# A change to a kernel

A Trainium2 kernel in Tile. Each change is traced through the code before it is run; then its result is given, and at the end why.

## The inputs

From the reference program:

~~~python
D_MODEL = 2048
BATCH = 1
SEQ = 512
DEPTH = 1
DEC_BATCH = 8
DEC_SEQ = 8
PAST_LEN = 4096
PAGE_SIZE = 128
CONV_WIDTH = D_MODEL // 4
CONV_K = 3
ATT_WIDTH = D_MODEL // 4
ATT_HEADS_PER_GROUP = 4
ATT_HEAD_DIM = ATT_WIDTH // ATT_HEADS_PER_GROUP
DIL_GROUPS = ((128, 1), (512, 4), (2048, 16))
N_DIL = len(DIL_GROUPS)
N_ATT_HEADS = N_DIL * ATT_HEADS_PER_GROUP
POOL_WIDTH = D_MODEL - CONV_WIDTH - ATT_WIDTH
POOL_WINDOWS = (2, 4, 8, 16)
POOL_GROUP = POOL_WIDTH // len(POOL_WINDOWS)
POOL_BUF = max(POOL_WINDOWS) - 1
A_COLS = 3 * CONV_WIDTH
B_COLS = N_DIL * 3 * ATT_WIDTH
IN_COLS = A_COLS + B_COLS + POOL_WIDTH
D_FF = ((8 * D_MODEL // 3 + 127) // 128) * 128
FFN_CONV_K = 3
RMS_EPS = 1e-6
kernel_name = "hymba_conv_dilattn_pool_decoder_step"
_drawn_inputs = setup_inputs
def setup_inputs(seed: int = 0) -> dict:
    key = jax.random.key(seed)
    ks = jax.random.split(key, 24)
    f32 = jnp.float32
    def nrm(k, shape, s):
        return jax.random.normal(k, shape, f32) * s
    hh, dh = ATT_HEADS_PER_GROUP, ATT_HEAD_DIM
    return {
        "x_prompt": nrm(ks[0], (BATCH, SEQ, D_MODEL), 1.0),
        "x_sample": nrm(ks[1], (DEC_BATCH, DEC_SEQ, D_MODEL), 1.0),
        "cache_kv_w128": nrm(ks[2], (DEPTH, DEC_BATCH, min(DIL_GROUPS[0][0], PAST_LEN), 2, hh, dh), 1.0),
        "cache_kv_w512": nrm(ks[3], (DEPTH, DEC_BATCH, min(DIL_GROUPS[1][0], PAST_LEN), 2, hh, dh), 1.0),
        "cache_kv_w2048": nrm(ks[4], (DEPTH, DEC_BATCH, min(DIL_GROUPS[2][0], PAST_LEN), 2, hh, dh), 1.0),
        "state_conv_a": nrm(ks[5], (DEPTH, DEC_BATCH, CONV_K - 1, CONV_WIDTH), 1.0),
        "state_pool": nrm(ks[6], (DEPTH, DEC_BATCH, POOL_BUF, POOL_WIDTH), 1.0),
        "state_ffn_conv": nrm(ks[7], (DEPTH, DEC_BATCH, FFN_CONV_K - 1, D_FF), 1.0),
        "norm1": 1.0 + nrm(ks[8], (DEPTH, D_MODEL), 0.05),
        "w_in": nrm(ks[9], (DEPTH, D_MODEL, IN_COLS), D_MODEL ** -0.5),
        "conv_a_w": nrm(ks[10], (DEPTH, CONV_K, CONV_WIDTH), CONV_K ** -0.5),
        "w_out": nrm(ks[11], (DEPTH, D_MODEL, D_MODEL), D_MODEL ** -0.5),
        "pool_w": nrm(ks[12], (DEPTH, len(POOL_WINDOWS), POOL_GROUP, POOL_GROUP), POOL_GROUP ** -0.5),
        "pool_scale": 1.0 + nrm(ks[13], (DEPTH, POOL_WIDTH), 0.1),
        "norm2": 1.0 + nrm(ks[14], (DEPTH, D_MODEL), 0.05),
        "w_gate": nrm(ks[15], (DEPTH, D_MODEL, D_FF), D_MODEL ** -0.5),
        "w_up": nrm(ks[16], (DEPTH, D_MODEL, D_FF), D_MODEL ** -0.5),
        "ffn_conv_w": nrm(ks[17], (DEPTH, FFN_CONV_K, D_FF), FFN_CONV_K ** -0.5),
        "w_down": nrm(ks[18], (DEPTH, D_FF, D_MODEL), D_FF ** -0.5),
        "final_norm": 1.0 + nrm(ks[19], (D_MODEL,), 0.05),
    }
def setup_inputs(seed=0):
    import zlib
    import numpy as np
    out = dict(_drawn_inputs(seed))
    spreads = {}
    factors = {}
    for name, (base, spread) in spreads.items():
        noise = np.random.default_rng([zlib.crc32(name.encode()), seed]).standard_normal(out[name].shape)
        drawn = base * np.exp(spread * noise) if base else spread * noise
        out[name] = __import__('jax').numpy.asarray(drawn.astype(out[name].dtype))
    for name, factor in factors.items():
        out[name] = (out[name] * factor).astype(out[name].dtype)
    return out
~~~

## The kernel

This version passes the check below. Parts that the changes do not touch are left out, as marked.

~~~python
import math
from contextlib import ExitStack
import numpy as np
import concourse.bass as bass
import concourse.tile as tile
from concourse import mybir
from concourse.masks import make_identity
from concourse._compat import with_exitstack
F32 = mybir.dt.float32
F32R = mybir.dt.float32r
AF = mybir.ActivationFunctionType
ALU = mybir.AluOpType
AX = mybir.AxisListType
P = 128
D = 2048
KD = D // P
NP = 512
NB = 8
NT = 8
HALF = 288
TOK = 2 * HALF
DFF = 5504
NF = DFF // P
EPS = 1e-6
ATT0 = 1536
POOL0 = 6144
DILS = ((128, 1), (512, 4), (2048, 16))
POOLW = (2, 4, 8, 16)
EA = 2 + NP + NB * 10
EC = 15 + NP + NB * 23
# ... lines 31 to 36 stand in the diff
    c = np.zeros((P, C_END), np.float32)
    p = np.arange(P)
    r, ii = p // 32, p % 32
    q = (4 * ii + r)[:, None]
    d = q + 128 - np.arange(256)[None, :]
    c[:, C_G0:C_G0 + 256] = np.where((d >= 0) & (d <= 128), d * gs[0], FAR)
    step = ii[:, None] + 96 - np.arange(224)[None, :]
    c[:, C_G12:C_G12 + 224] = np.where(step >= 0, 4 * step * gs[1], FAR)
    c[:, C_G12 + 224:C_G12 + 448] = np.where((step >= 0) & (step % 4 == 0), 4 * step * gs[2], FAR)
# ... lines 46 to 53 left out
    for g, (_, dil) in enumerate(DILS):
# ... lines 55 to 57 left out
    c[0:64, C_S:C_S + 576] = ds
    c[:, C_F:C_F + 32] = (p % 32)[:, None] == np.arange(32)[None, :]
    c[:, C_R:C_R + 16] = 1.0 / (np.arange(16) + 1.0)
    return c
@with_exitstack
def decoder_step(ctx: ExitStack, tc, I, O):
    nc = tc.nc
    dma = nc.sync.dma_start
    PS = bass.MemoryType.PSUM
    cp = ctx.enter_context(tc.tile_pool(name="const", bufs=1))
    sl = ctx.enter_context(tc.tile_pool(name="slots", bufs=1))
# ... lines 69 to 83 stand in the diff
    def eslot_raw(tag, n):
        return sl.tile([P, n], F32, tag=tag, bufs=SLOT_BUFS[tag], name=nm(tag))
# ... lines 86 to 103 stand in the diff
        nc.vector.tensor_sub(lo[:, :n], dst, hi[:, :n].bitcast(F32))
        return hi, lo
    def wunit(w, k0, nk, c0):
        return wload(w[k0 * P:(k0 + nk) * P, c0:c0 + P].rearrange("(k p) c -> p k c", p=P), nk * P,
                     (("p (k c) -> p k c",), dict(k=nk)))
    def mm3(acc, wh, wl, xt, first, last):
        for h in range(2):
            xh = xt[:, 0, h * HALF:(h + 1) * HALF]
            xl = xt[:, 1, h * HALF:(h + 1) * HALF]
            o = acc[:, h, :HALF]
            nc.tensor.matmul(o, wh, xh, start=first, stop=False)
            nc.tensor.matmul(o, wh, xl, start=False, stop=False)
            nc.tensor.matmul(o, wl, xh, start=False, stop=last)
    def project(w, c0, xs, order):
        acc = acc_tile()
# ... lines 119 to 128 stand in the diff
            nc.scalar.activation(dst[0], src, AF.Copy)
            nc.vector.tensor_sub(dst[1], src, dst[0].bitcast(F32))
        else:
            nc.scalar.activation(dst[0], src, AF.Copy, scale=scale)
            nc.vector.scalar_tensor_tensor(dst[1], src, scale, dst[0].bitcast(F32),
                                           op0=ALU.mult, op1=ALU.subtract)
    def rsqrt(mk, ss, out):
        v, t = mk(), mk()
        nc.vector.tensor_scalar(v, ss, 1.0 / D, EPS, op0=ALU.mult, op1=ALU.add)
# ... lines 138 to 143 left out
    def prm(t):
        return t[:, 0:NP]
    def smp(t):
        return t[:, NP:TOK]
    def smp_bt(t):
        return t[:, NP:TOK].rearrange("p (b t) -> p b t", b=NB)
    def halves(t):
        return t.rearrange("p (h t) -> p h t", h=2)
# ... lines 152 to 155 left out
    with tc.tile_pool(name="ph0", bufs=1) as p0:
# ... lines 157 to 171 left out
        pv = ps_tile()
# ... lines 173 to 177 left out
        for c in range(4):
            if c:
                load_x(c)
            for kk in range(4):
                k = c * 4 + kk
                xt = slot("xs")
                xr = p0.tile([P, TOK], F32, tag="xr", bufs=3, name=nm("xr"))
                for js in ((0, 1, 2), (3, 4)):
                    pt = ps_tile()
# ... lines 187 to 211 left out
        for j in range(5):
            n = P if j < 4 else 64
            pt = ps_tile()
            src = r1p[:, j:j + 1] if j < 4 else r1s
            nc.tensor.transpose(pt[:, :n], src.to_broadcast([n, P]), ident[:n, :n])
            nc.vector.tensor_copy(rstd1[:, j * P:j * P + n], pt[:, :n])
    allk = list(range(KD))
    y_d = [dp.tile([P, TOK], F32, name=f"yd{k}") for k in range(KD)]
    p1 = ctx.enter_context(ExitStack())
    at = p1.enter_context(tc.tile_pool(name="att", bufs=1))
    T576 = 8
    def t576():
        return at.tile([P, TOK], F32, tag="t576", bufs=T576, name=nm("t576"))
    pm = at.tile([P, 1696], F32, name="pm")
    nc.gpsimd.memset(pm, 0.0)
    caches = [I["cache_kv_w128"][0], I["cache_kv_w512"][0], I["cache_kv_w2048"][0]]
    kvp = [O[2][0, 0], O[4][0, 0], O[6][0, 0]]
# ... lines 229 to 274 stand in the diff
                                 k[0][:, off - P + c0:off + P], start=True, stop=True, tile_position=(0, 32 * r))
            for g in (1, 2):
                for r in range(4):
                    nc.tensor.matmul(s[32 * r:32 * r + 32, 128 + g * P:128 + (g + 1) * P],
                                     q[g][:, off + r:off + P:4], class_view(k[g], r),
                                     start=True, stop=True, tile_position=(0, 32 * r))
            sb = at.tile([P, 512], F32, tag="sb", bufs=2, name=nm("sb"))
            nc.vector.scalar_tensor_tensor(sb[:, c0:256], cst[:, C_G0 + c0:C_G0 + 256], ch, s[:, c0:256],
                                           op0=ALU.mult, op1=ALU.add)
            tb = cst[:, C_G12:C_G12 + 448].rearrange("p (g x) -> p g x", g=2)[:, :, 96 - 32 * T:224 - 32 * T]
            nc.vector.scalar_tensor_tensor(sb[:, 256:].rearrange("p (g x) -> p g x", g=2), tb, ch,
                                           s[:, 256:].rearrange("p (g x) -> p g x", g=2),
                                           op0=ALU.mult, op1=ALU.add)
            mx = at.tile([P, 1], F32, tag="mx", bufs=3, name=nm("mx"))
            nc.vector.tensor_reduce(mx, sb[:, c0:], axis=AX.X, op=ALU.max, negate=True)
            l = at.tile([P, 1], F32, tag="l", bufs=3, name=nm("l"))
# ... lines 291 to 297 stand in the diff
            nc.scalar.copy(pT[:, c0:], pt[:, c0:])
            o = ps_tile()
            for a in range(c0 // P, 4):
                for r in range(4):
                    va = vn[0][:, T - 1 + a, :] if a < 2 else vn[a - 1][:, r, :]
                    nc.tensor.matmul(o[32 * r:32 * r + 32, :P], pT[:, a * P + 32 * r:a * P + 32 * r + 32], va,
                                     start=a == c0 // P, stop=a == 3, tile_position=(0, 32 * r))
            ob = at.tile([P, P], F32, tag="ob", bufs=2, name=nm("ob"))
            nc.scalar.activation(ob, o[:, :P], AF.Copy, scale=rl)
            ot = ps_tile()
# ... lines 308 to 334 stand in the diff
                        qb = eslot_raw("eq", 1024)
# ... lines 336 to 342 stand in the diff
                        qv = qb.rearrange("p (a r d) -> p a r d", r=nk, d=P)
                    else:
                        qv = qb.rearrange("p (r d) -> p r d", d=P)
# ... lines 346 to 369 stand in the diff
            nc.tensor.transpose(pc[:64, 192 + g * 64:256 + g * 64], ss[:, 384 + g * 64:448 + g * 64],
                                ident[:64, :64])
        pts = at.tile([P, 192], F32, tag="pts", bufs=1, name=nm("pts"))
# ... lines 373 to 379 stand in the diff
            for tt in range(2):
                nc.gpsimd.tensor_copy(
                    pmx[:, :, 32:164].rearrange("p b (r x) -> p b r x", x=33)[:, :, :, 4 * tt],
# ... lines 383 to 389 stand in the diff
                j = i % 4
                nc.tensor.matmul(o[32 * j:32 * j + 32, :P], lhsT, rhs, start=i < 4, stop=i >= 51,
# ... lines 392 to 490 stand in the diff
            acc = acc_tile()
            for kk in range(2):
                mm3(acc, hi[:, kk * P:(kk + 1) * P], lo[:, kk * P:(kk + 1) * P], dsl[kk], kk == 0, kk == 1)
# ... lines 494 to 551 stand in the diff
            for g, rows in ((2, 51), (1, 63), (0, 60)):
                win = DILS[g][0]
                n = win - 8
                for a in range(0, n, rows):
                    e_ = min(n, a + rows)
                    yield (kvs[g][b, a:e_].rearrange("r v h d -> (r v h d)"),
                           caches[g][b, a + 8:e_ + 8].rearrange("r v h d -> (r v h d)"))
    pieces = list(roll_pieces())
    TOTAL_STEPS = 16 + 2 * NF + 16 * len(CHUNKS)
    done = [0, 0]
# ... lines 562 to 586 stand in the diff
        nc.vector.tensor_add(halves(x), acc, halves(xr))
        sq = ssq if m == 0 else tmp()
# ... lines 589 to 599 stand in the diff
    rstd2 = tp.tile([P, TOK], F32, name="rstd2")
    ssb = tmp()
# ... lines 602 to 607 stand in the diff
    for j in range(3):
        nc.tensor.transpose(pf[:, j * NF:(j + 1) * NF], fr[:, j, :], ident[:NF, :NF])
    nc.vector.tensor_copy(fcw.rearrange("p j f -> p (j f)"), pf[:, :3 * NF])
    sf = I["state_ffn_conv"][0].rearrange("b r c -> (b r) c")
    f0 = 0
    for ci, nf in enumerate(CHUNKS):
        hn = tp.tile([P, P], F32, tag="hn", bufs=1, name=nm("hn"))
        for f in range(nf):
            dma(hn[f * 16:(f + 1) * 16, :], sf[:, (f0 + f) * P:(f0 + f + 1) * P])
        hp = ps_tile()
        nc.tensor.transpose(hp[:, :nf * 16], hn[:nf * 16, :], ident[:nf * 16, :nf * 16])
        ht = tp.tile([P, 7, 16], F32, tag="ht", bufs=2, name=nm("ht"))
        nc.scalar.copy(ht[:, :nf, :], hp[:, :nf * 16].rearrange("p (f r) -> p f r", r=16))
        nst = tp.tile([P, 7 * 18], F32, tag="nst", bufs=2, name=nm("nst"))
        acts = []
        for f in range(nf):
            ff = f0 + f
            acc = project(w_g, ff * P, h2, allk)
# ... lines 626 to 628 left out
            ev = ext_a(e)
            nc.gpsimd.tensor_copy(ev[:, :, 0:2], ht[:, f, :].rearrange("p (b r) -> p b r", b=NB))
            evac(e[:, 2:2 + NP], ev[:, :, 2:10], acc, rstd2)
            lasts = e[:, NP:NP + 90].rearrange("p (a x) -> p a x", x=10)[:, :, 0:2]
# ... lines 633 to 635 left out
            L = EA - 2
# ... lines 637 to 646 left out
            acc = project(w_u, ff * P, h2, allk)
# ... lines 648 to 653 left out
        sp = ps_tile()
        nc.tensor.transpose(sp[:18 * nf, :P], nst[:, :18 * nf], ident)
        so = tp.tile([P, P], F32, tag="so3", bufs=1, name=nm("so3"))
        nc.scalar.copy(so[:18 * nf, :], sp[:18 * nf, :P])
        cs = slice(f0 * P, (f0 + nf) * P)
        for f in range(nf):
            fs = slice((f0 + f) * P, (f0 + f + 1) * P)
            dma(O[12][0, 0][:, fs], so[2 * f:2 * f + 2, :])
            dma(O[13][0].rearrange("b r c -> (b r) c")[:, fs], so[2 * nf + 16 * f:2 * nf + 16 * f + 16, :])
        for m in range(KD):
            acc = acc_tile()
            hi, lo = wunit(w_d, f0, nf, m * P)
            for f in range(nf):
                mm3(acc, hi[:, f * P:(f + 1) * P], lo[:, f * P:(f + 1) * P], acts[f], f == 0, f == nf - 1)
            nc.vector.tensor_add(halves(x1[m]), acc[:, :, :HALF], halves(x1[m]))
# ... lines 669 to 675 stand in the diff
        dma(gb[c], I["final_norm"][c * 1024:(c + 1) * 1024].partition_broadcast(P))
    yp, ys = O[0][0], O[1].rearrange("b t d -> (b t) d")
    for j in range(5):
        n = P if j < 4 else 64
        outs = [sl.tile([P, 1024], F32, tag="xs", bufs=16, name=nm("fo")) for _ in range(2)]
        sq4 = tp.tile([P, 4], F32, tag="sq4", bufs=2, name=nm("sq4"))
        for c in range(4):
            pt = ps_tile()
            for a in range(4):
                x = x1[c * 4 + a]
                src = x[:, j * P:(j + 1) * P] if j < 4 else smp(x)
# ... lines 687 to 697 left out
        dst = yp[j * P:(j + 1) * P] if j < 4 else ys
# ... lines 699 to 705 left out
         (1, 1, 15, 1024), (1, 8, 15, 1024), (1, 1, 2, 5504), (1, 8, 2, 5504)]
def kernel(**inputs):
    import concourse.bacc as _bacc
    from concourse.bass_utils import run_bass_kernel_spmd as _run
    nc = _bacc.Bacc("TRN2", target_bir_lowering=False, num_devices=1, dynamic_dma_scratch_size=1024)
    arrays, I, O = {}, {}, []
    for name in _INS + ["consts"]:
        a = np.ascontiguousarray(inputs[name]) if name != "consts" else shape_constants()
        arrays[f"in_{name}_dram"] = a
# ... lines 715 to 721 stand in the diff
~~~

## The check

Each version is built for the chip and then run in the instruction-level simulator with its race detector on. The run must end, and the outputs must be finite and agree with the reference within bounds. A version can fail by a data race, a semaphore race, a deadlock, NaN or inf, wrong values, a read of memory that it has not written, or a refusal by the build. The simulator fills memory that was never written with NaN and refuses most reads of bytes that still belong to an earlier tile. Tile gives a tile its slot at its first write; tiles of one tag take their slots in the order in which the code first writes them, while other ready work may be reordered; a deadlock over slots is found when the kernel is built.

## Change 1, to the kernel above

~~~diff
--- before.py
+++ after.py
@@ -31,6 +31,9 @@
 SC = 128 ** -0.5
 FAR = 1e36
 CHUNKS = (6, 6, 6, 6, 6, 6, 5, 2)
+RATE_MAIN = (2.4, 3.0)
+RATE_TAIL = (3.0, 3.5)
+HEAD_MIX = (0, 3, 3)
 C_G0, C_G12, C_S, C_F, C_R, C_END = 0, 256, 704, 1280, 1312, 1328
 def shape_constants():
     gs = [2.0 ** (-8.0 * (4 * g + 1) / 12.0) for g in range(3)]
@@ -69,15 +72,16 @@
     wp = ctx.enter_context(tc.tile_pool(name="weights", bufs=3))
     dp = ctx.enter_context(tc.tile_pool(name="spill", bufs=1, space=bass.MemoryType.DRAM))
     pacc = ctx.enter_context(tc.tile_pool(name="pacc", bufs=2, space=PS))
-    pss = ctx.enter_context(tc.tile_pool(name="pss", bufs=4, space=PS))
+    pss = ctx.enter_context(tc.tile_pool(name="pss", bufs=1, space=PS))
     uid = [0]
     def nm(s):
         uid[0] += 1
         return f"{s}_{uid[0]}"
     def acc_tile():
         return pacc.tile([P, 2, 512], F32, tag="acc", name=nm("acc"))
-    def ps_tile():
-        return pss.tile([P, 512], F32, tag="ps", name=nm("ps"))
+    PS_BUFS = {"ps": 2, "s": 1, "pt": 1}
+    def ps_tile(tag="ps"):
+        return pss.tile([P, 512], F32, tag=tag, bufs=PS_BUFS[tag], name=nm(tag))
     SLOT_BUFS = {"xs": 16, "ek": 2, "ev": 3, "eq": 1}
     def slot(tag):
         return sl.tile([P, 2, TOK], F32R, tag=tag, bufs=SLOT_BUFS[tag], name=nm(tag))
@@ -86,18 +90,21 @@
     ident = cp.tile([P, P], F32, name="ident")
     make_identity(nc, ident)
     cst = cp.tile([P, C_END], F32, name="cst")
-    ones = cp.tile([P, P], F32, name="ones")
-    nc.gpsimd.memset(ones, 1.0)
     vec = cp.tile([P, 68], F32, name="vec")
-    fcw = cp.tile([P, 3, NF], F32, name="fcw")
     rstd1 = cp.tile([P, TOK], F32, name="rstd1")
     G1, G2, CAW, PSC = 0, 16, 32, 44
     def col(i):
         return vec[:, i:i + 1]
+    last_w = [None]
+    def dma_paced(out, in_):
+        i = dma(out, in_)
+        tc.add_manual_dep(i.ins, last_w[0].ins.name,
+                          mybir.DependencyInfo(mybir.DependencyClass.NoSync, mybir.DependencyReason.DATA),
+                          reason="paced by the weights")
     def wload(src, n, view=None):
         raw = wp.tile([P, 1024], F32, tag="wr", name=nm("wr"))
         dst = raw[:, :n]
-        dma(dst if view is None else dst.rearrange(*view[0], **view[1]), src)
+        last_w[0] = dma(dst if view is None else dst.rearrange(*view[0], **view[1]), src)
         hi = wp.tile([P, 1024], F32R, tag="wh", name=nm("wh"))
         lo = wp.tile([P, 1024], F32R, tag="wl", name=nm("wl"))
         nc.scalar.activation(hi[:, :n], dst, AF.Copy)
@@ -119,10 +126,11 @@
         n = len(order)
         for u in range(0, n, 8):
             ks = order[u:u + 8]
-            hi, lo = wunit(w, ks[0], len(ks), c0)
+            k0 = min(ks)
+            hi, lo = wunit(w, k0, len(ks), c0)
             for j, k in enumerate(ks):
-                mm3(acc, hi[:, j * P:(j + 1) * P], lo[:, j * P:(j + 1) * P], xs[k],
-                    u + j == 0, u + j == n - 1)
+                ws = slice((k - k0) * P, (k - k0 + 1) * P)
+                mm3(acc, hi[:, ws], lo[:, ws], xs[k], u + j == 0, u + j == n - 1)
         return acc[:, :, :HALF]
     def split_sb(dst, src, scale=None):
         if scale is None:
@@ -229,46 +237,37 @@
     kvs = [O[3][0], O[5][0], O[7][0]]
     def class_view(t, r):
         return t[:, r:NP:4]
-    def natural_prompt(t, g, kv, h, blocks):
+    def natural(g, h, k, v, vd):
+        for kv, t in ((0, k), (1, v)):
+            blocks = [3] if g == 0 and kv == 0 else [0, 1, 2, 3]
+            pt = ps_tile()
+            for a in blocks:
+                src = t[:, a * P:(a + 1) * P] if g == 0 else class_view(t, a)
+                nc.tensor.transpose(pt[:, a * P:(a + 1) * P], src, ident)
+            b0 = blocks[0]
+            n = at.tile([P, 4, P], F32, tag=("kn", "vn")[kv], bufs=(1, 4)[kv], name=nm("nat"))
+            nc.scalar.copy(n[:, b0:, :], pt[:, b0 * P:].rearrange("p (a d) -> p a d", d=P))
+            if g == 0:
+                dma(kvp[0][:, kv, h, :], n[:, 3, :])
+            else:
+                dma(kvp[g][:, kv, h, :].rearrange("(i r) d -> i r d", r=4), n)
         pt = ps_tile()
-        for a in blocks:
-            if g == 0:
-                src = t[:, a * P:(a + 1) * P]
-            else:
-                src = class_view(t, a)
-            nc.tensor.transpose(pt[:, a * P:(a + 1) * P], src, ident)
-        b0 = blocks[0]
-        n = at.tile([P, 4, P], F32, tag="kn" if kv == 0 else "vn", bufs=2 if kv == 0 else 4, name=nm("nat"))
-        nc.scalar.copy(n[:, b0:, :], pt[:, b0 * P:].rearrange("p (a d) -> p a d", d=P))
-        if g == 0:
-            dma(kvp[0][:, kv, h, :], n[:, 3, :])
-        else:
-            dma(kvp[g][:, kv, h, :].rearrange("(i r) d -> i r d", r=4), n)
+        nc.tensor.transpose(pt[:64, 0:P], smp(k), ident)
+        nc.tensor.transpose(pt[:64, P:2 * P], smp(v), ident)
+        ns = at.tile([64, 2 * P], F32, tag="ns", bufs=2, name=nm("ns"))
+        nc.scalar.copy(ns, pt[:64, :2 * P])
+        win = DILS[g][0]
+        for kv in range(2):
+            dma(kvs[g][:, win - 8:win, kv, h, :], ns[:, kv * P:(kv + 1) * P])
+        dma(vd[:, g, :], ns[:, P:])
         return n
-    def natural_sample(t, tag, bufs):
-        pt = ps_tile()
-        nc.tensor.transpose(pt[:64, :P], smp(t), ident)
-        n = at.tile([64, P], F32, tag=tag, bufs=bufs, name=nm(tag))
-        nc.scalar.copy(n, pt[:64, :P])
-        return n
-    def rows_out(n, g, kv, h):
-        win = DILS[g][0]
-        dma(kvs[g][:, win - 8:win, kv, h, :], n)
     qbn = [0]
-    def att_head(h, q, k, vT):
-        ch = -(2.0 ** (-8.0 * h / 12.0))
-        vn, vs = [], []
-        for g in range(3):
-            vn.append(natural_prompt(vT[g], g, 1, h, [0, 1, 2, 3]))
-            n = natural_sample(vT[g], "vns", 4)
-            rows_out(n, g, 1, h)
-            vs.append(n)
-            natural_prompt(k[g], g, 0, h, [3] if g == 0 else [0, 1, 2, 3])
-            rows_out(natural_sample(k[g], "kns", 2), g, 0, h)
-        yb = at.tile([P, TOK], F32, tag="yb", bufs=2, name=nm("yb"))
+    slope = [-(2.0 ** (-8.0 * h / 12.0)) for h in range(4)]
+    def att_prompt(h, q, k, vn, yb):
+        ch = slope[h]
         for T in range(4):
             off = T * P
-            s = ps_tile()
+            s = ps_tile("s")
             c0 = 128 if T == 0 else 0
             for r in range(4):
                 nc.tensor.matmul(s[32 * r:32 * r + 32, c0:256], q[0][:, off + r:off + P:4],
@@ -291,7 +290,7 @@
             nc.scalar.activation(sb[:, c0:], sb[:, c0:], AF.Exp, bias=mx, scale=1.0, accum_out=l)
             rl = at.tile([P, 1], F32, tag="rl", bufs=3, name=nm("rl"))
             nc.vector.reciprocal(rl, l)
-            pt = ps_tile()
+            pt = ps_tile("pt")
             for a in range(c0 // P, 4):
                 nc.tensor.transpose(pt[:, a * P:(a + 1) * P], sb[:, a * P:(a + 1) * P], ident)
             pT = at.tile([P, 512], F32, tag="pT", bufs=2, name=nm("pT"))
@@ -308,27 +307,38 @@
             nc.tensor.transpose(ot[:, :P], ob, ident)
             nc.vector.tensor_copy(yb[:, off:off + P].rearrange("p (i r) -> p r i", r=4),
                                   ot[:, :P].rearrange("p (r i) -> p r i", r=4))
-        qd = []
+    def sample_new(h, q, k):
+        sn = ps_tile()
         for g in range(3):
-            n = natural_sample(q[g], "qns", 2)
-            d = dp.tile([64, P], F32, name=nm("qd"))
-            dma(d, n)
-            qd.append(d)
-        st = at.tile([P, 3, NB, NT], F32, tag="st", bufs=1, name=nm("st"))
+            nc.tensor.matmul(sn[:64, g * 64:(g + 1) * 64], smp(q[g]), smp(k[g]), start=True, stop=True)
+        snb = at.tile([64, 192], F32, tag="snb", bufs=2, name=nm("snb"))
+        nc.vector.scalar_tensor_tensor(snb, cst[:64, C_S + 384:C_S + 576], slope[h], sn[:64, :192],
+                                       op0=ALU.mult, op1=ALU.add)
+        pt = ps_tile()
         for g in range(3):
+            nc.tensor.transpose(pt[:64, g * P:(g + 1) * P], smp(q[g]), ident)
+        qn = at.tile([64, 3 * P], F32, tag="qn", bufs=1, name=nm("qn"))
+        nc.scalar.copy(qn, pt[:64, :3 * P])
+        qd = dp.tile([64, 3, P], F32, name=nm("qd"))
+        dma(qd.rearrange("r g d -> r (g d)"), qn)
+        return snb, qd
+    def cache_rows(t, g, kv, h, b0, per):
+        ka = caches[g][b0:b0 + per, :, kv, h, :]
+        if g == 0:
+            dma_paced(t[:, :per * P].rearrange("p (b d) -> p b d", b=per), ka.rearrange("b i d -> i b d"))
+        elif g == 1:
+            for b in range(per):
+                dma_paced(t[:, b * 512:(b + 1) * 512].rearrange("p (r d) -> p r d", r=4),
+                          ka[b].rearrange("(i r) d -> i r d", r=4))
+        else:
+            dma_paced(t.rearrange("p (r d) -> p r d", r=8), ka[0].rearrange("(i r) d -> i r d", r=16)[:, 0:8, :])
+    def sample_scores(h, qd, st):
+        for g in (2, 1, 0):
             nk = (1, 4, 8)[g]
             per = 8 // nk
             for b0 in range(0, NB, per):
                 kt = eslot_raw("ek", 1024)
-                ka = caches[g][b0:b0 + per, :, 0, h, :]
-                if g == 0:
-                    dma(kt.rearrange("p (b d) -> p b d", b=8), ka.rearrange("b i d -> i b d"))
-                elif g == 1:
-                    for b in range(per):
-                        dma(kt[:, b * 512:(b + 1) * 512].rearrange("p (r d) -> p r d", r=4),
-                            ka[b].rearrange("(i r) d -> i r d", r=4))
-                else:
-                    dma(kt.rearrange("p (r d) -> p r d", r=8), ka[0].rearrange("(i r) d -> i r d", r=16)[:, 0:8, :])
+                cache_rows(kt, g, 0, h, b0, per)
                 for b in range(per):
                     qbn[0] += 1
                     if qbn[0] % 3 == 0:
@@ -336,7 +346,8 @@
                     else:
                         qb = at.tile([P, 1024], F32, tag="qb", bufs=2, name=nm("qb"))
                     bb = b0 + b
-                    dma(qb, qd[g][bb * 8:(bb + 1) * 8, :].rearrange("t d -> (t d)").partition_broadcast(P))
+                    dma_paced(qb.rearrange("p (t d) -> p t d", d=P),
+                              qd[bb * 8:(bb + 1) * 8, g, :].partition_broadcast(P))
                     kb = kt[:, b * nk * P:(b + 1) * nk * P].rearrange("p (r d) -> p r d", r=nk)
                     if nk < 8:
                         kb = kb.unsqueeze(1).to_broadcast([P, 8 // nk, nk, P])
@@ -346,24 +357,25 @@
                     nc.gpsimd.tensor_mul(qv, qv, kb)
                     nc.vector.tensor_reduce(st[:, g, bb, :], qb.rearrange("p (t d) -> p t d", d=P),
                                             axis=AX.X, op=ALU.add)
+                    yield
+    pmx = pm.rearrange("p (b x) -> p b x", x=424)
+    def sample_values(h, st, snb, vd, yb):
         sa = ps_tile()
         for g in range(3):
             nc.tensor.transpose(sa[:64, g * P:(g + 1) * P], st[:, g].rearrange("p b t -> p (b t)"), ident)
-        sn = ps_tile()
-        for g in range(3):
-            nc.tensor.matmul(sn[:64, g * 64:(g + 1) * 64], smp(q[g]), smp(k[g]),
-                             start=True, stop=True)
         ss = at.tile([64, 576], F32, tag="ss", bufs=1, name=nm("ss"))
-        nc.vector.scalar_tensor_tensor(ss[:, :384], cst[:64, C_S:C_S + 384], ch, sa[:64, :384],
+        nc.vector.scalar_tensor_tensor(ss[:, :384], cst[:64, C_S:C_S + 384], slope[h], sa[:64, :384],
                                        op0=ALU.mult, op1=ALU.add)
-        nc.vector.scalar_tensor_tensor(ss[:, 384:], cst[:64, C_S + 384:C_S + 576], ch, sn[:64, :192],
-                                       op0=ALU.mult, op1=ALU.add)
+        nc.gpsimd.tensor_copy(ss[:, 384:], snb)
         mx = at.tile([64, 1], F32, tag="mxs", bufs=2, name=nm("mx"))
         nc.vector.tensor_reduce(mx, ss, axis=AX.X, op=ALU.max, negate=True)
         l = at.tile([64, 1], F32, tag="ls", bufs=2, name=nm("l"))
         nc.scalar.activation(ss, ss, AF.Exp, bias=mx, scale=1.0, accum_out=l)
         nc.vector.reciprocal(l, l)
         nc.vector.tensor_scalar(ss, ss, l, None, op0=ALU.mult)
+        vs = at.tile([64, 3, P], F32, tag="vs", bufs=1, name=nm("vs"))
+        dma_paced(vs, vd)
+        yield
         pc = ps_tile()
         for g in range(3):
             nc.tensor.transpose(pc[:, g * 64:(g + 1) * 64], ss[:, g * P:(g + 1) * P], ident[:64, :64])
@@ -373,7 +385,6 @@
         ptn = at.tile([64, 192], F32, tag="ptn", bufs=1, name=nm("ptn"))
         nc.scalar.copy(pts, pc[:, :192])
         nc.scalar.copy(ptn, pc[:64, 192:384])
-        pmx = pm.rearrange("p (b x) -> p b x", x=424)
         for rd in range(2):
             pr = [pts[:, g * 64 + rd * 32:g * 64 + rd * 32 + 32] for g in range(3)]
             nc.gpsimd.tensor_copy(pmx[:, :, 0:8], pr[0].rearrange("p (b t) -> p b t", b=4))
@@ -383,7 +394,8 @@
                     pr[1].rearrange("p (b a r) -> p b a r", b=4, a=2)[:, :, tt, :])
             nc.gpsimd.tensor_copy(pmx[:, :, 160:424].rearrange("p b (t x) -> p b t x", x=33)[:, :, :, 0],
                                   pr[2].rearrange("p (b t) -> p b t", b=4))
-            o = ps_tile()
+            yield
+            o = ps_tile("s")
             cnt = [0]
             def pv(lhsT, rhs):
                 i = cnt[0]
@@ -392,99 +404,127 @@
                                  tile_position=(0, 32 * j), skip_group_check=True)
                 cnt[0] += 1
             for g in range(3):
-                pv(ptn[:, g * 64 + rd * 32:g * 64 + rd * 32 + 32], vs[g])
-            for g in range(3):
+                pv(ptn[:, g * 64 + rd * 32:g * 64 + rd * 32 + 32], vs[:, g, :])
+            for g in (2, 1, 0):
                 nk = (1, 4, 8)[g]
                 per = (4, 2, 1)[g]
                 base = (0, 1, 5)[g]
                 for c in range(0, 4, per):
-                    b0 = rd * 4 + c
                     vt = eslot_raw("ev", 1024)
-                    va = caches[g][b0:b0 + per, :, 1, h, :]
-                    if g == 0:
-                        dma(vt[:, :512].rearrange("p (b d) -> p b d", b=4), va.rearrange("b i d -> i b d"))
-                    elif g == 1:
-                        for b in range(per):
-                            dma(vt[:, b * 512:(b + 1) * 512].rearrange("p (r d) -> p r d", r=4),
-                                va[b].rearrange("(i r) d -> i r d", r=4))
-                    else:
-                        dma(vt.rearrange("p (r d) -> p r d", r=8),
-                            va[0].rearrange("(i r) d -> i r d", r=16)[:, 0:8, :])
+                    cache_rows(vt, g, 1, h, rd * 4 + c, per)
                     for b in range(per):
                         for r in range(nk):
                             po = (c + b) * 416 + (base + r) * 32
                             pv(pm[:, po:po + 32], vt[:, (b * nk + r) * P:(b * nk + r + 1) * P])
+                    yield
             ob = at.tile([P, P], F32, tag="ob", bufs=2, name=nm("ob"))
             nc.scalar.copy(ob, o[:, :P])
             ot = ps_tile()
             nc.tensor.matmul(ot[:, :32], ob, cst[:, C_F:C_F + 32], start=True, stop=True)
             nc.vector.tensor_copy(yb[:, NP + rd * 32:NP + rd * 32 + 32], ot[:, :32])
         dma(y_d[4 + h], yb)
+    scores, values = [], []
+    clock = [0, 0.0, 0.0]
+    hooks = {}
+    def post(delay, fn):
+        hooks.setdefault(clock[0] + delay, []).append(fn)
+    def pump(queue, due):
+        while due >= 1 and queue:
+            try:
+                next(queue[0][0])
+                due -= 1
+            except StopIteration:
+                queue.pop(0)[1]()
+        return min(due, 1.0)
+    def step(rs, rv):
+        for fn in hooks.pop(clock[0], []):
+            fn()
+        clock[1] = pump(scores, clock[1] + rs)
+        clock[2] = pump(values, clock[2] + rv)
+        clock[0] += 1
     def in_proj(c0):
         return project(w_in, c0, xk, allk)
-    for h in range(4):
-        q, k, v = [], [], []
+    def evac(prompt, sample, acc, r):
+        nc.vector.tensor_mul(prompt[:, 0:HALF], acc[:, 0, :], r[:, 0:HALF])
+        nc.vector.tensor_mul(prompt[:, HALF:NP], acc[:, 1, 0:NP - HALF], r[:, HALF:NP])
+        nc.vector.tensor_mul(sample, acc[:, 1, NP - HALF:].rearrange("p (b t) -> p b t", b=NB), smp_bt(r))
+    def head_tiles(h):
+        q, k, vn = [], [], []
+        vd = dp.tile([64, 3, P], F32, name=nm("vd"))
         for g in range(3):
-            for s, dst in enumerate((q, k, v)):
+            for s in range(3):
                 acc = in_proj(ATT0 + g * 1536 + s * 512 + h * P)
                 t = t576()
                 if s == 0:
                     nc.vector.scalar_tensor_tensor(halves(t), acc, SC, halves(rstd1), op0=ALU.mult, op1=ALU.mult)
+                    q.append(t)
                 else:
                     nc.vector.tensor_mul(halves(t), acc, halves(rstd1))
-                dst.append(t)
-        att_head(h, q, k, v)
-    def evac(prompt, sample, acc, r):
-        nc.vector.tensor_mul(prompt[:, 0:HALF], acc[:, 0, :], r[:, 0:HALF])
-        nc.vector.tensor_mul(prompt[:, HALF:NP], acc[:, 1, 0:NP - HALF], r[:, HALF:NP])
-        nc.vector.tensor_mul(sample, acc[:, 1, NP - HALF:].rearrange("p (b t) -> p b t", b=NB), smp_bt(r))
-    sp_state = I["state_pool"][0]
-    pwn = []
-    for u in range(2):
-        pwn.append(None)
+                    if s == 1:
+                        k.append(t)
+                    else:
+                        vn.append(natural(g, h, k[g], t, vd))
+                if (g, s) == (2, 2):
+                    yb = at.tile([P, TOK], F32, tag="yb", bufs=2, name=nm("yb"))
+                    att_prompt(h, q, k, vn, yb)
+                    snb, qd = sample_new(h, q, k)
+                    st = at.tile([P, 3, NB, NT], F32, tag="st", bufs=2, name=nm("st"))
+                    scores.append((sample_scores(h, qd, st),
+                                   lambda: values.append((sample_values(h, st, snb, vd, yb), lambda: None))))
+                yield
     def ext_c(t):
         return t[:, 15 + NP:].rearrange("p (b x) -> p b x", x=23)
-    sp_nat = at.tile([120, 1024], F32, tag="qb", bufs=2, name="sp_nat")
-    dma(sp_nat, sp_state.rearrange("b r c -> (b r) c"))
-    nst = at.tile([P, 8, 15], F32, name="pst_p")
+    npl = at.tile([P, 8, 15], F32, name="npl")
     pw = I["pool_w"][0]
-    for gi, w in enumerate(POOLW):
-        dsl = []
-        for c in range(2):
-            j = gi * 2 + c
-            acc = in_proj(POOL0 + j * P)
-            e = at.tile([P, EC], F32, tag="ec", bufs=3, name=nm("ec"))
-            nc.gpsimd.memset(e[:, 0:15], 0.0)
-            hp = ps_tile()
-            nc.tensor.transpose(hp[:, :120], sp_nat[:, j * P:(j + 1) * P], ident[:120, :120])
-            ev = ext_c(e)
-            nc.scalar.copy(ev[:, :, 0:15], hp[:, :120].rearrange("p (b r) -> p b r", b=NB))
-            evac(e[:, 15:15 + NP], ev[:, :, 15:23], acc, rstd1)
-            nc.gpsimd.tensor_copy(nst[:, j, :], e[:, NP:NP + 15])
-            sst = at.tile([P, 120], F32, tag="ob", bufs=2, name=nm("sst"))
-            nc.gpsimd.tensor_copy(sst.rearrange("p (b r) -> p b r", b=NB), ev[:, :, 8:23])
-            sp = ps_tile()
-            nc.tensor.transpose(sp[:120, :P], sst, ident)
-            so = at.tile([120, P], F32, tag="ob", bufs=2, name=nm("so"))
-            nc.scalar.copy(so, sp[:120, :P])
-            dma(O[11][0].rearrange("b r c -> (b r) c")[:, j * P:(j + 1) * P], so)
-            cur, span = e, 1
-            while span < w:
-                nx = at.tile([P, EC], F32, tag="ec", bufs=3, name=nm("ec"))
-                lo_ = 2 * span - 1
-                nc.gpsimd.tensor_add(nx[:, lo_:], cur[:, lo_:], cur[:, lo_ - span:EC - span])
-                cur, span = nx, span * 2
-            dtl = t576()
-            nc.vector.scalar_tensor_tensor(prm(dtl), cur[:, 15:15 + NP], 1.0 / w, e[:, 15:15 + NP],
-                                           op0=ALU.mult, op1=ALU.subtract)
-            nc.vector.scalar_tensor_tensor(smp_bt(dtl), ext_c(cur)[:, :, 15:23], 1.0 / w, ev[:, :, 15:23],
-                                           op0=ALU.mult, op1=ALU.subtract)
-            hd = at.tile([P, 16], F32, tag="hd", bufs=2, name=nm("hd"))
-            nc.vector.tensor_mul(hd[:, :w - 1], cur[:, 15:14 + w], cst[:, C_R:C_R + w - 1])
-            nc.vector.tensor_sub(dtl[:, 0:w - 1], hd[:, :w - 1], e[:, 15:14 + w])
-            ds_ = slot("ek")
-            split_sb((ds_[:, 0], ds_[:, 1]), dtl)
-            dsl.append(ds_)
+    def state_rows(src, n, outs):
+        sp = ps_tile()
+        nc.tensor.transpose(sp[:n, :P], src, ident)
+        so = at.tile([n, P], F32, tag="so", bufs=1, name=nm("so"))
+        nc.scalar.copy(so, sp[:n, :P])
+        for dst, a, b in outs:
+            dma(dst, so[a:b, :])
+    def pool_tiles():
+        sp_nat = eslot_raw("eq", 1024)
+        dma(sp_nat[:120, :], I["state_pool"][0].rearrange("b r c -> (b r) c"))
+        for gi in (3, 2, 1, 0):
+            w = POOLW[gi]
+            dsl = []
+            for c in range(2):
+                j = gi * 2 + c
+                e = at.tile([P, EC], F32, tag="ec", bufs=3, name=nm("ec"))
+                nc.gpsimd.memset(e[:, 0:15], 0.0)
+                hp = ps_tile()
+                nc.tensor.transpose(hp[:, :120], sp_nat[:120, j * P:(j + 1) * P], ident[:120, :120])
+                ev = ext_c(e)
+                nc.scalar.copy(ev[:, :, 0:15], hp[:, :120].rearrange("p (b r) -> p b r", b=NB))
+                acc = in_proj(POOL0 + j * P)
+                evac(e[:, 15:15 + NP], ev[:, :, 15:23], acc, rstd1)
+                cur, span = e, 1
+                while span < w:
+                    nx = at.tile([P, EC], F32, tag="ec", bufs=3, name=nm("ec"))
+                    lo_ = 2 * span - 1
+                    nc.gpsimd.tensor_add(nx[:, lo_:], cur[:, lo_:], cur[:, lo_ - span:EC - span])
+                    cur, span = nx, span * 2
+                nc.gpsimd.tensor_copy(npl[:, j, :], e[:, NP:NP + 15])
+                sst = at.tile([P, 120], F32, tag="sst", bufs=2, name=nm("sst"))
+                nc.gpsimd.tensor_copy(sst.rearrange("p (b r) -> p b r", b=NB), ev[:, :, 8:23])
+                dtl = t576()
+                nc.vector.scalar_tensor_tensor(prm(dtl), cur[:, 15:15 + NP], 1.0 / w, e[:, 15:15 + NP],
+                                               op0=ALU.mult, op1=ALU.subtract)
+                nc.vector.scalar_tensor_tensor(smp_bt(dtl), ext_c(cur)[:, :, 15:23], 1.0 / w, ev[:, :, 15:23],
+                                               op0=ALU.mult, op1=ALU.subtract)
+                hd = at.tile([P, 16], F32, tag="hd", bufs=2, name=nm("hd"))
+                nc.vector.tensor_mul(hd[:, :w - 1], cur[:, 15:14 + w], cst[:, C_R:C_R + w - 1])
+                nc.vector.tensor_sub(dtl[:, 0:w - 1], hd[:, :w - 1], e[:, 15:14 + w])
+                ds_ = slot("ek")
+                split_sb((ds_[:, 0], ds_[:, 1]), dtl)
+                dsl.append(ds_)
+                rows = O[11][0].rearrange("b r c -> (b r) c")[:, j * P:(j + 1) * P]
+                post(1, lambda sst=sst, rows=rows: state_rows(sst, 120, [(rows, 0, 120)]))
+                if c:
+                    post(1, lambda gi=gi, dsl=dsl: pool_map(gi, dsl))
+                yield
+    def pool_map(gi, dsl):
         for m in range(2):
             hi, lo = wload(pw[gi, :, m * P:(m + 1) * P].rearrange("(k p) c -> p k c", p=P), 256,
                            (("p (k c) -> p k c",), dict(k=2)))
@@ -494,58 +534,95 @@
             z = t576()
             j = gi * 2 + m
             nc.scalar.activation(halves(z), acc[:, :, :HALF], AF.Copy, scale=col(PSC + j))
-            dma(y_d[8 + j], z)
-    sp = ps_tile()
-    nc.tensor.transpose(sp[:120, :P], nst.rearrange("p j r -> p (j r)"), ident)
-    so = at.tile([120, P], F32, tag="ob", bufs=2, name=nm("so"))
-    nc.scalar.copy(so, sp[:120, :P])
-    for j in range(8):
-        dma(O[10][0, 0][:, j * P:(j + 1) * P], so[j * 15:(j + 1) * 15, :])
+            if gi:
+                dma(y_d[8 + j], z)
+            else:
+                late[8 + j] = z
+        if gi == 0:
+            state_rows(npl.rearrange("p j r -> p (j r)"), 120,
+                       [(O[10][0, 0][:, j * P:(j + 1) * P], j * 15, (j + 1) * 15) for j in range(8)])
+    late = {}
     def ext_a(t):
         return t[:, 2 + NP:2 + NP + 80].rearrange("p (b x) -> p b x", x=10)
-    sa_nat = at.tile([16, 512], F32, tag="sb", bufs=2, name="sa_nat")
-    dma(sa_nat, I["state_conv_a"][0].rearrange("b r c -> (b r) c"))
-    nca = at.tile([P, 72], F32, name="nca")
-    ya3 = None
-    for i in range(4):
-        acc = in_proj(i * P)
-        xa = t576()
-        nc.vector.tensor_mul(halves(xa), acc, halves(rstd1))
-        acc = in_proj(1024 + i * P)
-        gc = t576()
-        nc.vector.tensor_mul(halves(gc), acc, halves(rstd1))
-        e = at.tile([P, EA + 8], F32, tag="ec", bufs=3, name=nm("ea"))
-        nc.gpsimd.memset(e[:, 0:2], 0.0)
+    def conv_a_tiles():
+        sa_nat = at.tile([16, 512], F32, tag="sb", bufs=2, name="sa_nat")
+        dma(sa_nat, I["state_conv_a"][0].rearrange("b r c -> (b r) c"))
         hp = ps_tile()
-        nc.tensor.transpose(hp[:, :16], sa_nat[:, i * P:(i + 1) * P], ident[:16, :16])
-        ev = ext_a(e)
-        nc.scalar.copy(ev[:, :, 0:2], hp[:, :16].rearrange("p (b r) -> p b r", b=NB))
-        nc.gpsimd.tensor_mul(e[:, 2:2 + NP], prm(xa), prm(gc))
-        nc.gpsimd.tensor_mul(ev[:, :, 2:10], smp_bt(xa), smp_bt(gc))
-        lasts = e[:, NP:NP + 90].rearrange("p (a x) -> p a x", x=10)[:, :, 0:2]
-        nc.gpsimd.tensor_copy(nca[:, 2 * i:2 * i + 2], e[:, NP:NP + 2])
-        nc.gpsimd.tensor_copy(nca[:, 8 + 16 * i:24 + 16 * i].rearrange("p (b r) -> p b r", r=2), lasts[:, 1:, :])
-        L = EA - 2
-        cu = at.tile([P, EA], F32, tag="ec", bufs=3, name=nm("cu"))
-        nc.scalar.activation(cu[:, :L], e[:, 0:L], AF.Copy, scale=col(CAW + i))
-        for jj in (1, 2):
-            nc.vector.scalar_tensor_tensor(cu[:, :L], e[:, jj:jj + L], col(CAW + 4 * jj + i), cu[:, :L],
-                                           op0=ALU.mult, op1=ALU.add)
-        cr = t576()
-        nc.gpsimd.tensor_mul(prm(cr), cu[:, 0:NP], prm(rstd1))
-        nc.gpsimd.tensor_mul(smp_bt(cr), cu[:, NP + 2:NP + 82].rearrange("p (b x) -> p b x", x=10)[:, :, 0:8],
-                             smp_bt(rstd1))
-        acc = in_proj(512 + i * P)
-        ya = t576()
-        nc.vector.tensor_mul(halves(ya), acc, halves(cr))
-        dma(y_d[i], ya)
-    sp = ps_tile()
-    nc.tensor.transpose(sp[:72, :P], nca, ident)
-    so = at.tile([72, P], F32, tag="ob", bufs=2, name=nm("so"))
-    nc.scalar.copy(so, sp[:72, :P])
-    dma(O[8][0, 0].rearrange("r (i c) -> i r c", c=P), so[0:8, :])
-    for i in range(4):
-        dma(O[9][0].rearrange("b r c -> (b r) c")[:, i * P:(i + 1) * P], so[8 + 16 * i:24 + 16 * i, :])
+        for i in range(4):
+            nc.tensor.transpose(hp[:, 16 * i:16 * i + 16], sa_nat[:, i * P:(i + 1) * P], ident[:16, :16])
+        ha = at.tile([P, 64], F32, name="ha")
+        nc.scalar.copy(ha, hp[:, :64])
+        nca = at.tile([P, 72], F32, name="nca")
+        for i in range(4):
+            acc = in_proj(i * P)
+            xa = t576()
+            nc.vector.tensor_mul(halves(xa), acc, halves(rstd1))
+            yield
+            acc = in_proj(1024 + i * P)
+            gc = t576()
+            nc.vector.tensor_mul(halves(gc), acc, halves(rstd1))
+            e = at.tile([P, EA + 8], F32, tag="ec", bufs=3, name=nm("ea"))
+            nc.gpsimd.memset(e[:, 0:2], 0.0)
+            ev = ext_a(e)
+            nc.gpsimd.tensor_copy(ev[:, :, 0:2], ha[:, 16 * i:16 * i + 16].rearrange("p (b r) -> p b r", b=NB))
+            nc.gpsimd.tensor_mul(e[:, 2:2 + NP], prm(xa), prm(gc))
+            nc.gpsimd.tensor_mul(ev[:, :, 2:10], smp_bt(xa), smp_bt(gc))
+            lasts = e[:, NP:NP + 90].rearrange("p (a x) -> p a x", x=10)[:, :, 0:2]
+            nc.gpsimd.tensor_copy(nca[:, 2 * i:2 * i + 2], e[:, NP:NP + 2])
+            nc.gpsimd.tensor_copy(nca[:, 8 + 16 * i:24 + 16 * i].rearrange("p (b r) -> p b r", r=2), lasts[:, 1:, :])
+            L = EA - 2
+            cu = at.tile([P, EA], F32, tag="ec", bufs=3, name=nm("cu"))
+            nc.scalar.activation(cu[:, :L], e[:, 0:L], AF.Copy, scale=col(CAW + i))
+            for jj in (1, 2):
+                nc.vector.scalar_tensor_tensor(cu[:, :L], e[:, jj:jj + L], col(CAW + 4 * jj + i), cu[:, :L],
+                                               op0=ALU.mult, op1=ALU.add)
+            cr = t576()
+            nc.gpsimd.tensor_mul(prm(cr), cu[:, 0:NP], prm(rstd1))
+            nc.gpsimd.tensor_mul(smp_bt(cr), cu[:, NP + 2:NP + 82].rearrange("p (b x) -> p b x", x=10)[:, :, 0:8],
+                                 smp_bt(rstd1))
+            yield
+            acc = in_proj(512 + i * P)
+            ya = t576()
+            nc.vector.tensor_mul(halves(ya), acc, halves(cr))
+            dma(y_d[i], ya)
+            if i == 3:
+                outs = [(O[8][0, 0].rearrange("r (i c) -> i r c", c=P), 0, 8)]
+                outs += [(O[9][0].rearrange("b r c -> (b r) c")[:, i * P:(i + 1) * P], 8 + 16 * i, 24 + 16 * i)
+                         for i in range(4)]
+                post(1, lambda: state_rows(nca, 72, outs))
+            yield
+    def take(gen, n):
+        for _ in range(n):
+            if next(gen, gen) is gen:
+                return
+            step(*rate[0])
+    rate = [(0.0, 0.0)]
+    ca, cc = conv_a_tiles(), pool_tiles()
+    take(head_tiles(0), 9)
+    for h in range(1, 4):
+        rate[0] = RATE_MAIN
+        ht = head_tiles(h)
+        take(ca, HEAD_MIX[h - 1])
+        take(ht, 9)
+    rate[0] = RATE_TAIL
+    take(ca, 12)
+    take(cc, 8)
+    while hooks or scores or values:
+        step(2.0, 4.0)
+    for _ in list(ca) + list(cc):
+        pass
+    order = [0, 1, 2, 3, 4, 5, 6, 7, 14, 15, 12, 13, 10, 11, 8, 9]
+    ytag = ["ev"] * 3 + ["xs"] * 13
+    htag = ["ek", "ek", "eq"] + ["xs"] * 3 + ["ev"] * 3 + ["xs"] * 7
+    yk = {}
+    for n_, k in enumerate(order):
+        yk[k] = slot(ytag[n_])
+        if k in late:
+            yr = late[k]
+        else:
+            yr = wp.tile([P, 1024], F32, tag="wr", name=nm("wr"))[:, :TOK]
+            dma(yr, y_d[k])
+        split_sb((yk[k][:, 0], yk[k][:, 1]), yr)
     p1.close()
     def roll_pieces():
         for b in range(NB):
@@ -562,25 +639,17 @@
     def roll():
         done[0] += 1
         while done[1] < len(pieces) and done[1] * (TOTAL_STEPS - 12) < done[0] * len(pieces):
-            dma(*pieces[done[1]])
+            dma_paced(*pieces[done[1]])
             done[1] += 1
     x1p = ctx.enter_context(tc.tile_pool(name="x1", bufs=1))
     tp = ctx.enter_context(tc.tile_pool(name="ph3", bufs=1))
     w_out = I["w_out"][0]
     def tmp():
         return tp.tile([P, TOK], F32, tag="tmp", bufs=6, name=nm("tmp"))
-    order = list(range(8, 16)) + list(range(0, 8))
-    etags = ["ek", "ek", "ev", "ev", "ev", "eq"]
-    yk = {}
-    for n_, k in enumerate(order):
-        yk[k] = slot(etags[n_] if n_ < 6 else "xs")
-        yr = tmp()
-        dma(yr, y_d[k])
-        split_sb((yk[k][:, 0], yk[k][:, 1]), yr)
     x1, h2 = [], []
     ssq = tp.tile([P, TOK], F32, tag="ssq", bufs=1, name="ssq")
     for m in range(KD):
-        xr = tmp()
+        xr = wp.tile([P, 1024], F32, tag="wr", name=nm("wr"))[:, :TOK]
         dma(xr, xraw_d[m])
         acc = project(w_out, m * P, yk, order)
         x = x1p.tile([P, TOK], F32, name=f"x1_{m}")
@@ -589,11 +658,13 @@
         nc.scalar.activation(sq, x, AF.Square)
         if m:
             nc.gpsimd.tensor_add(ssq, ssq, sq)
-        hh = slot("xs" if m < 6 or m >= 12 else etags[m - 6])
+        hh = slot(htag[m])
         split_sb((hh[:, 0], hh[:, 1]), x, col(G2 + m))
         x1.append(x)
         h2.append(hh)
         roll()
+    ones = tp.tile([P, P], F32, name="ones")
+    nc.gpsimd.memset(ones, 1.0)
     sqp = acc_tile()
     for h in range(2):
         nc.tensor.matmul(sqp[:, h, :HALF], ones, ssq[:, h * HALF:(h + 1) * HALF], start=True, stop=True)
@@ -602,6 +673,7 @@
     nc.scalar.copy(halves(ssb), sqp[:, :, :HALF])
     rsqrt(tmp, ssb, rstd2)
     w_g, w_u, w_d = I["w_gate"][0], I["w_up"][0], I["w_down"][0]
+    fcw = tp.tile([P, 3, NF], F32, name="fcw")
     fr = tp.tile([NF, 3, P], F32, name="fr")
     dma(fr, I["ffn_conv_w"][0].rearrange("j (f p) -> f j p", p=P))
     pf = ps_tile()
@@ -669,7 +741,7 @@
             roll()
         f0 += nf
     while done[1] < len(pieces):
-        dma(*pieces[done[1]])
+        dma_paced(*pieces[done[1]])
         done[1] += 1
     gb = [sl.tile([P, 1024], F32, tag="xs", bufs=16, name=nm("gb")) for _ in range(2)]
     for c in range(2):
@@ -715,7 +787,7 @@
         I[name] = nc.dram_tensor(f"in_{name}_dram", a.shape, mybir.dt.from_np(a.dtype), kind="ExternalInput").ap()
     for i, shape in enumerate(_OUTS):
         O.append(nc.dram_tensor(f"out_{i}_dram", shape, F32, kind="ExternalOutput").ap())
-    with tile.TileContext(nc) as tc:
+    with tile.TileContext(nc, schedule_with_timeline_sim=True) as tc:
         decoder_step(tc, I, O)
     r = _run(nc, [arrays], core_ids=[0])
     return tuple(r.results[0][f"out_{i}_dram"] for i in range(len(_OUTS)))
~~~

### Trace

1. The diff, in order.
 - Constants: `RATE_MAIN = (2.4, 3.0)`, `RATE_TAIL`, `HEAD_MIX = (0, 3, 3)` drive a Python-level interleave.
 - `pss` changes from four "ps" slots to "ps" 2, "s" 1, "pt" 1.
 - `ones` and `fcw` move to `tp`; `dma_paced` adds NoSync edges to the last weight load.
 - `project` slices weights by `k - k0`.
 - `natural` merges the transposes and adds tags "ns", "vs", "snb", "qn" and DRAM tile `vd`.
 - `att_prompt` takes "s" and "pt"; `sample_scores` and `sample_values` become generators. The latter's `o` takes "s".
 - `step`, `pump`, `post` interleave them with `head_tiles`, `conv_a_tiles`, `pool_tiles`.
 - The y loads move before `p1.close()`; `late` keeps two y tiles in SBUF; the `xr` loads use "wr".
 - The context gains `schedule_with_timeline_sim=True`.

2. PSUM space. `acc` is 2 x 512 fp32, so two banks, times 2 slots: 4 banks. "ps" 2 + "s" 1 + "pt" 1 = 4 banks. The Trainium skill's PSUM page gives 8 banks per partition, so the sum fits exactly.

3. `project` with the new order. First unit 0..7 has `k0` 0, the second has 8. For `w_out` the second unit is 14,15,12,13,10,11,8,9; `min` is 8, and k = 14 reads columns 768:896. Eight rows of w load contiguously, so each k meets its own weights. This closes.

4. `dma_paced`: can `last_w[0]` be None? The first paced DMA is in `sample_scores`, which is pumped only after head 0's nine projections have called `wload`. The edge points back to an earlier instruction. Closed.

5. Closures. `lambda: values.append((sample_values(h, st, snb, vd, yb), ...))` binds the locals of one `head_tiles` frame, and each head has its own frame. The `post` lambdas bind `sst`, `rows`, `gi`, `dsl` by default argument. No late binding goes wrong.

6. `ones` and `fcw`: `ones` is memset before the `sqp` matmul; `fcw` is written by `nc.vector.tensor_copy(fcw...` after `pf`, before the FFN loop. Closed.

7. Question: with one "s" slot, can `att_prompt` be emitted while a `sample_values` accumulator `o = ps_tile("s")` is open across a `yield`? That needs a count of yields.
 - `sample_scores`: one yield per b, 8 per g, 24 in all.
 - `sample_values`: yield 1 after `dma_paced(vs, vd)`; per rd, one after the pm copies, then 4 + 2 + 1 = 7. Total 17. In rd 0, `o` is first written while reaching yield 3, and `nc.scalar.copy(ob, o[:, :P])` runs only on the way to yield 10. So `o` is open at counts 3 to 9, and for rd 1 at counts 11 to 17.
 - `pump` retires a generator only if `due >= 1` remains after its last yield.

8. Running the clock. Head 0 uses rate (0, 0), so nothing is pumped; its scores are queued at its ninth tile. Number the steps from head 1.
 - Head 1: steps 1-9. Cumulative score due is 2.4n. The values queue is empty, so its due caps at 1.0. `att_prompt(1)` is emitted before step 9, with no value generator: safe.
 - Head 2: `ca` steps 10-12, then tiles at steps 13-21. Scores 0 retires when 2.4n reaches 25: n = 11 (26.4). Values 0 gets 1 + 3 = 4 in step 11, then 7, 10, 13, 16 (step 15), and ends in step 16. Scores 1 needs 49: n = 21 (n = 20 gives 48). `att_prompt(2)` is emitted before step 21 with values empty: safe.
 - Head 3: `ca` steps 22-24, then tiles at steps 25-33. Values 1 starts in step 21 at 4, then 7, 10, 13, 16 (step 25), and ends in step 26. Scores 2 needs 73: n = 31 (74.4); n = 30 gives 72. Rounding moves a 72.0 by one yield but leaves 74.4 clear of 73.
 - In step 31 `values` receives head 2's generator and pumps 1 + 3 = 4 yields. Step 32 pumps 3 more: count 7.
 - The ninth tile of head 3 is emitted before step 33, and it calls `att_prompt(3, ...)`. Count 7 lies in 3..9, so `o` of head 2, rd 0 is open: four g = 2 units and one g = 1 unit written, no stop, no evacuation.

9. Is the overlap only a delay? In code order: `o` (tag "s") written, then `s` T = 0..3 (tag "s"), then the remaining `pv` and the copy out of `o`. `s` T = 0 needs the single slot, so it waits for every accessor of `o`, including `nc.scalar.copy(ob, o[:, :P])`. Other ready work may be reordered, so that copy could move ahead if nothing tied it. Its destination, however, is `ob` with `tag="ob", bufs=2`, the tag `att_prompt` uses in `ob = at.tile([P, P], F32, tag="ob", bufs=2, ...)`. Tiles of a tag are first written in code order, so the sample's `ob` comes after the four prompt `ob` tiles.
 - Prompt `ob` T = 0 is `activation(ob, o[:, :P], AF.Copy, scale=rl)`, fed by `pT`, `sb` and so by `s` T = 0.
 - The circle: `s` T = 0 waits for `o`'s release; that waits for the sample `ob`; that waits for prompt `ob` T = 0; that waits for `s` T = 0. No line breaks it, and the pattern is the same on every schedule since the emission order is fixed in Python.

10. Second place: "eq" with one slot. After step 33 scores 3 stands at 3; the tail rate 3.0 over the six remaining `ca` steps gives 21 by step 39. `pool_tiles` then writes `sp_nat` into "eq", read until the last pool tile's `hp`. Step 40 reaches yield 24, where `qbn` is 96, a multiple of 3: that `qb` also wants "eq". Until it runs, the g = 0 `kt` keeps one of two "ek" slots, while `dsl` needs both for `pool_map(3, ...)`, whose `acc` precedes later pool accumulators. This looks like another circle through `sp_nat`, of the same kind.

11. `pm` reuse: each rd rewrites the same nonzero columns, and the pool tracks reads before writes. `late[8]`, `late[9]` are `t576` tiles read by `split_sb` before `p1.close()`. Both close.

12. Weighing. The slot circle over "s" and "ob" at head 3 is certain from the printed counts and is met while the kernel is being built, ahead of any run; the "eq" circle is behind it and has the same form. No wrong value or race was found elsewhere. The forecast is a deadlock over slots, reported by the build.

Verdict before the run: it deadlocks (chance of passing: 5 in 100).

### Result

The version deadlocked.

~~~text
DeadlockException: Deadlock detected!
Tile ek_891_7187 (needed by I-7188, InstDMACopy from kernel.py::100) is waiting for a slot of tag 'ek' of pool 'slots' (bufs=2); all of that tag's slots are held by ek_887_7175, ek_889_7181.
Tile s_841_6961 (needed by I-6962, InstMatmult from kernel.py::273) is waiting for a slot of tag 's' of pool 'pss' (bufs=1); all of that tag's slots are held by s_812_6659.
Tile ev_932_7526 (needed by I-7527, InstDMACopy from kernel.py::100) is waiting for a slot of tag 'ev' of pool 'slots' (bufs=3); all of that tag's slots are held by ev_912_7352, ev_913_7362, ev_914_7372.
Tile vs_1035_8404 (needed by I-8405, InstDMACopy from kernel.py::100) is waiting for a slot of tag 'vs' of pool 'att' (bufs=1); all of that tag's slots are held by vs_808_6642.
Tile wh_1081_8733 (needed by I-8735, InstActivation from kernel.py::110) is waiting for a slot of tag 'wh' of pool 'weights' (bufs=3); all of that tag's slots are held by wh_1061_8587, wh_1066_8609, wh_1078_8679.
Tile wr_1114_8978 (needed by I-8979, InstDMACopy from kernel.py::107) is waiting for a slot of tag 'wr' of pool 'weights' (bufs=3); all of that tag's slots are held by wr_1080_8731, wr_1100_8846, wr_1103_8900.
If the tiles on a line above must be live at the same time, raise bufs= for their tag or give some of them another tag.
  line 790, in kernel: with tile.TileContext(nc, schedule_with_timeline_sim=True) as tc:
~~~

## Trying a fix

Steps 7 to 9 found this fault: `s_841_6961` is head 3's first `s`, and `s_812_6659` is head 2's open `o`. The repair owes that accumulator a bank `att_prompt` never takes. Step 10's circle through `sp_nat` and the single "eq" slot is mended too.

~~~diff
--- before.py
+++ after.py
@@ -291,5 +291,5 @@
             rl = at.tile([P, 1], F32, tag="rl", bufs=3, name=nm("rl"))
             nc.vector.reciprocal(rl, l)
-            pt = ps_tile("pt")
+            pt = ps_tile()
             for a in range(c0 // P, 4):
                 nc.tensor.transpose(pt[:, a * P:(a + 1) * P], sb[:, a * P:(a + 1) * P], ident)
@@ -396,5 +396,5 @@
                                   pr[2].rearrange("p (b t) -> p b t", b=4))
             yield
-            o = ps_tile("s")
+            o = ps_tile("pt")
             cnt = [0]
             def pv(lhsT, rhs):
@@ -485,5 +485,5 @@
             dma(dst, so[a:b, :])
     def pool_tiles():
-        sp_nat = eslot_raw("eq", 1024)
+        sp_nat = at.tile([P, 1024], F32, tag="qb", bufs=2, name="sp_nat")
         dma(sp_nat[:120, :], I["state_pool"][0].rearrange("b r c -> (b r) c"))
         for gi in (3, 2, 1, 0):
~~~

The open `o` alone uses "pt"; prompt transposes go through "ps", where each tile is evacuated before two more are needed. PSUM stays at 8 banks. `sp_nat` holds one "qb" slot, leaving one for items 22 and 23, while item 24 takes "eq"; no SBUF is added. The third pool tile's `ds_` must wait for `pool_map(3, dsl)`, which does not need it. The risk is a numerical or scheduling fault hidden behind the deadlock. Chance of passing: 77 in 100.

The patched version passed the check.

The pass confirms that the deadlock is gone; the patched version was not run on a chip. The two PSUM hunks cure the fault: the sample accumulator `o` no longer shares a PSUM tag with the prompt tiles. The price is the prompt transpose's own bank, since it now shares "ps". The `sp_nat` hunk removes the circle of step 10, but no run tested it alone, so its need is argued from the code, not proven.

## Why change 1 failed

The rule comes from the text of the check: a tile takes its slot at its first write, and tiles of one tag take theirs in code order. A tile must therefore not wait while all of its tag's slots are held by tiles whose last readers themselves depend on the waiting tile; a reader that only stands later in the code is no fault. Before the change `att_head` ran straight through: in code order each head's sample accumulator was copied out before the next head's prompt tiles were written.

On a chip. The build stops while the instructions are being ordered, so no program exists and nothing reaches a chip.

The trace in hindsight. The forecast of a deadlock was right. Steps 7 to 9 decided it, and their counts hold on recount.

Step 1 is false in "`natural` merges the transposes and adds tags "ns", "vs", "snb", "qn" and DRAM tile `vd`": it adds only "ns". "snb" and "qn" are in `sample_new`, "vs" is in `sample_values`, and `vd` is made in `head_tiles`.

Step 5 is false in "bind `sst`, `rows`, `gi`, `dsl` by default argument" as a statement on all `post` lambdas: `lambda: state_rows(nca, 72, outs)` has no default argument. It is safe because it is posted once and neither name is bound again.

Step 3 says "Eight rows of w" where `wunit` loads eight blocks of 128 rows; its conclusion holds.

Step 10's "eq" circle recounts correctly, but no line of the message shows it.

To carry over. When straight code becomes interleaved generators, list every tile left open across a yield. Check whether code emitted in that gap needs more slots of the same tag than are free, and whether the open tile's last reader depends on that code, for instance because the tile that evacuates it queues behind that code on another tag.
